# A change to a kernel

A Trainium2 kernel in Tile. Each change is traced through the code before it is run; then its result is given, and at the end why.

## The inputs

From the reference program:

~~~python
D_MODEL = 1024
BATCH = 1
SEQ = 256
DEPTH = 2
CHUNK = 64
HEAD_DIM = 64
N_HEADS_ATTN = 8
N_IDX_HEADS = 4
IDX_DIM = 64
TOPK_MAX = 256
Q_BLOCK = 64
N_HEADS_RET = 4
N_HEADS_MLSTM = 4
CONV_WIDTH = 4
ROPE_THETA = 10000.0
N_EXPERTS = 16
N_GROUPS = 4
EXPERTS_PER_GROUP = N_EXPERTS // N_GROUPS
TOP_K_EXPERTS = 2
D_FF_EXPERT = 256
LN_EPS = 1e-5
MIX_ATTN = N_HEADS_ATTN * HEAD_DIM
MIX_RET = N_HEADS_RET * HEAD_DIM
MIX_MLSTM = N_HEADS_MLSTM * HEAD_DIM
D_MIX = MIX_ATTN + MIX_RET + MIX_MLSTM
DEEPNORM_ALPHA = (2.0 * DEPTH) ** 0.25
DEEPNORM_BETA = (8.0 * DEPTH) ** -0.25
SPLIT_SIZES = (
    MIX_ATTN, MIX_ATTN, MIX_ATTN,
    N_IDX_HEADS * IDX_DIM, IDX_DIM, N_IDX_HEADS,
    MIX_RET, MIX_RET, MIX_RET, MIX_RET,
    MIX_MLSTM, MIX_MLSTM, MIX_MLSTM, MIX_MLSTM,
    N_HEADS_MLSTM, N_HEADS_MLSTM,
)
IN_PROJ_WIDTH = sum(SPLIT_SIZES)
SPLIT_OFFSETS = tuple(int(v) for v in np.cumsum((0,) + SPLIT_SIZES)[:-1])
SPLIT_POINTS = SPLIT_OFFSETS[1:]
~~~

The reference program's inputs, by name, type and shape:

~~~text
x: float32 [1, 256, 1024]
c: float32 [1, 1024]
positions: int32 [1, 256]
w_ada: float32 [2, 1024, 6144]
b_ada: float32 [2, 6144]
w_in: float32 [2, 1024, 3916]
i_bias: float32 [2, 4]
f_bias: float32 [2, 4]
conv_w: float32 [2, 4, 512]
conv_b: float32 [2, 512]
w_out: float32 [2, 1024, 1024]
ln_mix_g: float32 [2, 1024]
ln_mix_b: float32 [2, 1024]
w_router: float32 [1024, 16]
b_router: float32 [16]
w_gate: float32 [2, 16, 1024, 256]
w_up: float32 [2, 16, 1024, 256]
w_down: float32 [2, 16, 256, 1024]
ln_ffn_g: float32 [2, 1024]
ln_ffn_b: float32 [2, 1024]
~~~

## The kernel

This version passes the check below. Parts that the changes do not touch are left out, as marked.

~~~python
import math
from contextlib import ExitStack, nullcontext
import numpy as np
import concourse.bass as bass
import concourse.tile as tile
from concourse import mybir
from concourse.bass import ds
F32 = mybir.dt.float32
F32R = mybir.dt.float32r
BF = mybir.dt.bfloat16
I32 = mybir.dt.int32
U32 = mybir.dt.uint32
AF = mybir.ActivationFunctionType
OP = mybir.AluOpType
AX = mybir.AxisListType
P = 128
T = 256
D = 1024
KD = D // P
L = 2
E = 16
CAP = 64
EPS = 1e-5
ALPHA = (2.0 * L) ** 0.25
NEG = -1e30
HIDDEN = -3.0e38
TAKEN = -3.3e38
BEST = 3.0e38
WIDX = 332
WIN = (WIDX,) + (512,) * 7
AHEAD = 22
AHEAD_SPLIT = 400
NORM_FIRST = 4
DIRECT = 6
AHEADP = ((3, 5), (3, 5))
SP = ((3,), (3,))
DNS = ((7,), ())
LATE_ROWS = (False, True)
LATER = [{2: [(0, 5)], 6: [(0, 9), (1, 0), (1, 2)], 3: [(0, 6), (0, 7)], 5: [(0, 8)], 7: [(1, 3), (1, 1)], 1: [(0, 4)]}, {2: [(1, 5), (1, 8)], 6: [(1, 10), (1, 7), (1, 6)], 7: [(1, 9)]}]
EARLY = [[], [(1, 4)]]
LAST = [[(0, 10), (0, 11)], [(1, 11)]]
POOLED = [(1, 5), (0, 6), (0, 7)]
SLOT = {"ring": 1024, "X": 2048, "H": 2048, "O": 2048, "S": 2048, "P": 1024,
        "w": 512, "rope": 512, "sg": 512, "e": 512, "a": 512, "h": 256, "g0": 1024, "g1": 1024, "row": 1024}
BUFS = {"ring": 9, "X": 1, "H": 3, "O": 2, "S": 3, "P": 6,
        "w": 8, "rope": 4, "sg": 3, "e": 3, "a": 3, "h": 3, "g0": 1, "g1": 1, "row": 2}
BANKS = {"mm": 4, "s": 2, "t": 2}
PAR = {}
# ... lines 49 to 54 left out
NPAR = _n
W_OUT_ORDER = (6, 7, 4, 5, 0, 1, 2, 3)
class Stream:
    def __init__(self, nc, make, ahead):
        self.nc, self.make, self.ahead = nc, make, ahead
        self.src, self.index, self.tiles, self.at, self.stop = [], {}, {}, 0, None
    def add(self, key, ap, parts=4, tag="ring", which=None):
        n = ap.shape[-1] // parts
        for i in which or range(parts):
            self.index[key + (i,)] = len(self.src)
            self.src.append((key + (i,), ap[:, i * n:(i + 1) * n], tag))
    def advance(self, n):
        while self.at < min(n, len(self.src)):
            key, ap, tag = self.src[self.at]
            t = self.make(tag)
            w = ap.shape[-1]
            self.last = self.nc.sync.dma_start(t[:, :w], ap)
            self.tiles[key] = t
            self.at += 1
    def tile(self, key, k):
        if k == 0:
            self.two = self.get(key)
        return self.two
    def get(self, key):
        i = self.index[key]
        self.advance(min(i + 1 + self.ahead, self.stop or len(self.src)))
        return self.tiles.pop(key)
def trunk(tc, x_tok, x_chn, par, pos, rows, b_ada, w_ada, w_idx, w_in, w_out, w_gu, w_dn, out):
    with ExitStack() as ctx:
        _trunk(ctx, tc, x_tok, x_chn, par, pos, rows, b_ada, w_ada, w_idx, w_in, w_out, w_gu, w_dn, out)
def _trunk(ctx, tc, x_tok, x_chn, par, pos, rows, b_ada, w_ada, w_idx, w_in, w_out, w_gu, w_dn, out):
    nc = tc.nc
    V, A, G, PE = nc.vector, nc.scalar, nc.gpsimd, nc.tensor
    cst = ctx.enter_context(tc.tile_pool(name="cst", bufs=1))
    wk = ctx.enter_context(tc.tile_pool(name="wk", bufs=1))
    pools = {k: ctx.enter_context(tc.tile_pool(name="sb_" + k, bufs=n)) for k, n in BUFS.items()}
    banks = {k: ctx.enter_context(tc.tile_pool(name="ps_" + k, bufs=n, space=bass.MemoryType.PSUM)) for k, n in BANKS.items()}
    dram = ctx.enter_context(tc.tile_pool(name="dram", bufs=1, space=bass.MemoryType.DRAM))
    table = [dram.tile([DIRECT * P + 1, D], F32, name=f"table{l}") for l in range(L)]
    def ps(tag):
        return banks[tag].tile([P, 512], F32, name="ps_" + tag, tag=tag)
    def sb(tag, dt=F32):
        return pools[tag].tile([P, SLOT[tag]], dt, name="sb_" + tag, tag=tag)
    st = Stream(nc, sb, AHEAD)
    def chunk(l, n):
        return w_idx[l] if n == 0 else w_in[l, n - 1]
    def norm_rows(i):
        for j in range(2):
            st.add(("row", i, j), rows[2 * i + j, None, :].to_broadcast([P, D]), 1, "row")
    for l in range(L):
        if l == 0:
            st.add(("ada", l, 0), w_ada[l, 0])
            for i in range(4):
                if i < 3:
                    st.add(("ada", l, i + 1), w_ada[l, i + 1])
                for n in (0, 1):
                    st.add(("in", l, n), chunk(l, n), which=(i,))
        for la, na in EARLY[l]:
            st.add(("ada", la, na), w_ada[la, na])
        for n in range(8):
            if l or n > 1:
                st.add(("in", l, n), chunk(l, n))
            for la, na in LATER[l].get(n, ()):
                st.add(("ada", la, na), w_ada[la, na])
        norm_rows(2 * l)
        for n, which in ((0, (0, 1)), (1, (0, 1)), (0, (2,)), (1, (2,)), (0, (3,)), (1, (3,))):
            st.add(("out", l, n), w_out[l, n], which=which)
        for la, na in LAST[l]:
            st.add(("ada", la, na), w_ada[la, na])
        st.add(("gu", l, 0), w_gu[l, 0], 8, which=range(6))
        st.add(("dn", l, 0), w_dn[l, 0], 4, "P")
        st.add(("gu2", l, 1), w_gu[l, 1], 4, "S", range(2))
        st.add(("gu", l, 1), w_gu[l, 1], 8, which=(4, 5, 6))
        st.add(("dn", l, 1), w_dn[l, 1], 4, "P", (0, 1))
        st.add(("gu", l, 1), w_gu[l, 1], 8, "g0", which=(7,))
        st.add(("gu4", l, 0), w_gu[l, 0], 16, "w", range(12, 16))
        st.add(("gu2", l, 2), w_gu[l, 2], 4, "O", (0,))
        st.add(("gu", l, 2), w_gu[l, 2], 8, which=range(2, 6))
        st.add(("dn", l, 1), w_dn[l, 1], 4, "P", (2, 3))
        st.add(("gu", l, 2), w_gu[l, 2], 8, which=(6, 7))
        for p in range(2, E // 2):
            if p in SP[l]:
                st.add(("gu", l, p), w_gu[l, p], 8, which=range(2))
                st.add(("gu2", l, p), w_gu[l, p], 4, "S", (2,))
                st.add(("gu", l, p), w_gu[l, p], 8, which=(2, 3, 6, 7))
            elif p > 2:
                st.add(("gu", l, p), w_gu[l, p], 8)
            if p in DNS[l]:
                st.add(("dn", l, p), w_dn[l, p], 4, "P", (0, 1))
                st.add(("dn2", l, p), w_dn[l, p], 2, "S", (1,))
            else:
                st.add(("dn", l, p), w_dn[l, p], 4, "P")
            if p == 4:
                norm_rows(2 * l + 1)
    posi = cst.tile([P, 2], I32, name="posi")
    A.dma_start(posi, pos)
    pr = cst.tile([P, NPAR], F32, name="pr")
    nc.sync.dma_start(pr, par)
    xT = sb("H")
    st.advance(4)
    for i in range(4):
        nc.sync.dma_start(xT[:, i * 512:(i + 1) * 512], x_chn[:, i * 512:(i + 1) * 512])
        st.advance((8, 10, 12, 14)[i])
    def par_(k):
        return pr[:, PAR[k]]
    def act(o, i, f, bias=0.0, scale=1.0, accum=None):
        if accum is None:
            return A.activation(o, i, f, bias=bias, scale=scale)
        return A.activation(o, i, f, bias=bias, scale=scale, accum_out=accum)
    cact = cst.tile([P, KD], F32, name="cact")
    ce = cst.tile([P, 8], F32, name="ce")
# ... lines 166 to 170 left out
    rowz = cst.tile([P, 6, 256], F32, name="rowz")
# ... lines 172 to 176 left out
    bada = cst.tile([P, L, 8, 4], F32, name="bada")
    V.tensor_copy(bada, par_("bada").rearrange("p (l n j) -> p l n j", l=L, n=8))
    V.tensor_scalar(bada[:, :, :, 2:4], bada[:, :, :, 2:4], 1.0, None, op0=OP.add)
    ident = cst.tile([P, P], F32, name="ident")
# ... lines 181 to 183 left out
    ones = cst.tile([P, 1], F32, name="ones")
    V.memset(ones, 1.0)
    identb = cst.tile([P, P], BF, name="identb")
    V.tensor_copy(identb, ident)
    onesb = cst.tile([P, P], BF, name="onesb")
    V.memset(onesb, 1.0)
    blk = cst.tile([P, P], F32, name="blk")
# ... lines 191 to 193 left out
    cen = cst.tile([P, P], F32, name="cen")
    V.tensor_sub(cen, ident, blk)
    epsc = cst.tile([P, 1], F32, name="epsc")
    V.memset(epsc, EPS)
    unit = cst.tile([P, 2], F32, name="unit")
# ... lines 199 to 201 left out
    trin = cst.tile([P, P], BF, name="trin")
# ... lines 203 to 206 left out
    below = cst.tile([P, P], BF, name="below")
# ... lines 208 to 210 left out
    vis0 = cst.tile([P, 128], F32, name="vis0")
    V.memset(vis0, 0.0)
    V.memset(vis0[0:64, 64:128], HIDDEN)
    vis1 = cst.tile([P, 256], F32, name="vis1")
# ... lines 215 to 217 left out
    quad = cst.tile([P, 1], F32, name="quad")
    V.tensor_reduce(quad, ident.rearrange("p (g r) -> p g r", g=4)[:, :, 0], axis=AX.X, op=OP.add)
    sel16 = cst.tile([P, E], F32, name="sel16")
    V.tensor_reduce(sel16, ident.rearrange("p (g e) -> p e g", g=4)[:, 0:E, :], axis=AX.X, op=OP.add)
    iota64 = cst.tile([P, CAP], F32, name="iota64")
    G.iota(iota64, pattern=[[1, CAP]], base=1, channel_multiplier=0, allow_small_or_imprecise_dtypes=True)
    row0 = cst.tile([P, 2 * DIRECT], F32, name="row0")
    G.iota(row0, pattern=[[CAP, 2 * DIRECT]], base=0, channel_multiplier=0, allow_small_or_imprecise_dtypes=True)
    pidx = cst.tile([P, 1], F32, name="pidx")
    G.iota(pidx, pattern=[[0, 1]], base=1, channel_multiplier=1, allow_small_or_imprecise_dtypes=True)
    V.tensor_scalar(pidx[64:128, :], pidx[64:128, :], -64.0, None, op0=OP.add)
    hm = cst.tile([P, 4], F32, name="hm")
# ... lines 230 to 234 left out
    ropec = cst.tile([P, 2, 32], F32, name="ropec")
    ropes = cst.tile([P, 2, 32], F32, name="ropes")
    posf = cst.tile([P, 2], F32, name="posf")
    ang = sb("rope")[:, 0:64].rearrange("p (t f) -> p t f", t=2)
    kk = sb("rope")[:, 0:64].rearrange("p (t f) -> p t f", t=2)
# ... lines 240 to 243 left out
    MAGIC = 12582912.0
# ... lines 245 to 251 left out
    PI = 3.1415925
# ... lines 253 to 258 left out
    dec = cst.tile([P, 4, 256], F32, name="dec")
    rel = sb("e")[:, 0:256]
    G.iota(rel, pattern=[[1, 256]], base=0, channel_multiplier=-1, allow_small_or_imprecise_dtypes=True)
    lg8 = cst.tile([P, 1], F32, name="lg8")
# ... lines 263 to 269 left out
    identr = cst.tile([P, P], F32R, name="identr")
    V.tensor_copy(identr, ident)
    rankz = cst.tile([P, 256], BF, name="rankz")
# ... lines 273 to 279 left out
    modc = [cst.tile([P, 4, 8], F32, name=f"modc{l}") for l in range(L)]
    g1 = [[None, None] for _ in range(L)]
    def brow_of(l, n):
        half, kind = divmod(n, 6)
        r, c = divmod(4 * l + 2 * half + kind - 4, 3)
        return 32 * r + 32, brow[:, c, :]
    def ada_half(pa, l, n, i, bias=False):
        w = [st.get(("ada", l, n, i + j)) for j in range(2)]
        for g in range(4):
            k = 2 * i + g
            PE.matmul(pa[32 * g:32 * g + 32, :], cact[:, k:k + 1].to_broadcast([P, 32]), w[g // 2][:, (g % 2) * 512:(g % 2) * 512 + 512],
                      start=(i == 0), stop=(i == 2), tile_position=(0, 32 * g))
        if bias and i == 0:
            r, b = brow_of(l, n)
            PE.matmul(pa[0:32, :], ident[:, r:r + 1].to_broadcast([P, 32]), b, start=False, stop=False, tile_position=(0, 0))
    def ada_sums(l, n, tag, bias=False):
        pa = ps(tag)
        for i in (0, 2):
            ada_half(pa, l, n, i, bias)
        return pa
    def ada(l, n, tag="t"):
        a = sb("a")
        (V.tensor_copy if n < 4 and l == 0 else A.copy)(a, ada_sums(l, n, tag))
        modulation(l, n, a, quad, tag)
    pending = []
    def ada_pool(l, n):
        a = sb("a")
        for i in range(4):
            w = st.get(("ada", l, n, i))
            for j in range(2):
                k = 2 * i + j
                q = w[:, j * 512:(j + 1) * 512]
                o = a if k == 0 else q
                act(o, q, AF.Copy, scale=cact[:, k:k + 1])
                if k:
                    G.tensor_tensor(a, a, q, op=OP.add)
        return a
    def modulation(l, n, a, sel, tag, biased=False, after=None):
        half, kind = divmod(n, 6)
        pb = ps(tag)
        if kind > 3:
            kind -= 4
            if kind == 0:
                g1[l][half] = sb(f"g{half}")
            o = slice(kind * 512, kind * 512 + 512)
            if not biased:
                r, b = brow_of(l, n)
                V.tensor_tensor(a[r:r + 1, :], a[r:r + 1, :], b[r:r + 1, :], op=OP.add)
            with tc.issue_after(after.ins) if after else nullcontext():
                PE.matmul(pb, sel.to_broadcast([P, P]), a, start=True, stop=True)
            if half:
                act(g1[l][half][:, o], pb, AF.Identity, bias=unit[:, 0:1], scale=1.0 / ALPHA)
            else:
                act(g1[l][half][:, o], pb, AF.Identity, bias=ones)
        else:
            if sel is quad:
                for j in range(4):
                    PE.transpose(pb[:, j * P:(j + 1) * P], a[:, j * P:(j + 1) * P], ident)
                m = wk.tile([P, 4], F32, name="mod", tag="mod", bufs=2)
                V.tensor_reduce(m, pb.rearrange("p (j g r) -> p j g r", j=4, g=4)[:, :, :, 0], axis=AX.X, op=OP.add)
            else:
                m = pb[:, 0:4]
                for j in range(4):
                    PE.matmul(pb[:, j:j + 1], a[:, j * P:(j + 1) * P], sel, start=True, stop=True)
            V.tensor_tensor(modc[l][:, 2 * half:2 * half + 2, 2 * kind:2 * kind + 2], m.rearrange("p (s k) -> p s k", s=2),
                            bada[:, l, 4 * half + kind, :].rearrange("p (s k) -> p s k", s=2), op=OP.add)
    def split(hi, lo, src):
        A.copy(hi, src)
        V.tensor_tensor(lo, src, hi.bitcast(F32), op=OP.subtract)
    def wsplit(src, after=None):
        n = src.shape[-1]
        hi, lo = sb("w", F32R)[:, :n], sb("w", F32R)[:, :n]
        if after is not None:
            with tc.issue_after(normeda[min(after, 1)].ins):
                A.copy(hi, src)
            with tc.issue_after(normed.ins if after else lstat.last.ins):
                V.tensor_tensor(lo, src, hi.bitcast(F32), op=OP.subtract)
            return hi, lo
        with tc.high_priority(offset=AHEAD_SPLIT):
            split(hi, lo, src)
        return hi, lo
    def three(o, a, b, start, stop):
        PE.matmul(o, a[0], b[0], start=start, stop=False)
        PE.matmul(o, a[1], b[0], start=False, stop=False)
        return PE.matmul(o, a[0], b[1], start=False, stop=stop)
    def lstat(parts, eps=epsc):
        bs = wk.tile([P, 2, 6], F32, name="bs", tag="bs", bufs=2)
        for i, q in enumerate(parts):
            V.bn_stats(bs[:, i, :], q)
        mv = wk.tile([P, 2], F32, name="mv", tag="mv", bufs=2)
        lstat.last = V.bn_aggr(mv, bs)
        rs = wk.tile([P, 1], F32, name="rs", tag="rs", bufs=2)
        act(rs, mv[:, 1:2], AF.Ln, bias=eps)
        act(rs, rs, AF.Exp, scale=-0.5)
        return mv, rs
    def shift(m, rs):
        mr = wk.tile([P, 1], F32, name="mr", tag="mr", bufs=2)
        G.tensor_scalar(mr, m[:, 0:1], rs, -1.0, op0=OP.mult, op1=OP.mult)
        return mr
    def affine_rows(dst, xn, i, add=False):
        t = [st.get(("row", i, j, 0)) for j in range(2)]
        for c0 in (0, 512):
            for tt in range(2):
                o = slice(tt * D + c0, tt * D + c0 + 512)
                q = (xn if add else dst)[:, o]
                G.tensor_tensor(q, xn[:, o], t[0][:, c0:c0 + 512], op=OP.mult)
                G.tensor_tensor(q, q, t[1][:, c0:c0 + 512], op=OP.add)
                if add:
                    G.tensor_tensor(dst[:, o], dst[:, o], q, op=OP.add)
    def projections(l, hT, inputs=None):
        hv = [t.rearrange("p (k t) -> p k t", k=KD) for t in hT]
        def blocks(n, q=range(4)):
            for i in q:
                w = st.get(("in", l, n, i))
                for k in range(2):
                    yield 2 * i + k, w[:, k * WIN[n]:(k + 1) * WIN[n]]
        def rows_part(k, w, tiles, shared=False):
            for tt in range(2):
                three(tiles[tt], [h[:, k, tt * P:(tt + 1) * P] for h in hv], w, k == 0 and not (shared and tt),
                      k == KD - 1 and not (shared and tt == 0))
        def cols_part(k, w, tiles):
            for j, t in enumerate(tiles):
                three(t, [x[:, j * P:(j + 1) * P] for x in w], [h[:, k, :] for h in hv], k == 0 and j % 2 == 0,
                      k == KD - 1 and j % 2 == 1)
        def rows_proj(n, tiles):
            for k, w in blocks(n):
                rows_part(k, wsplit(w, k if n == 0 and k < NORM_FIRST else None), tiles)
            behind(n)
        def mixed_proj(n, rows, cols):
            for k, w in blocks(n):
                w = wsplit(w)
                rows_part(k, [x[:, 0:256] for x in w], rows, True)
                cols_part(k, [x[:, 256:512] for x in w], cols)
            behind(n)
        def behind(n):
            if l == 0 and n == 5:
                with tc.issue_after(st.last.ins):
                    nc.sync.dma_start(xres, x_tok)
            while pending:
                modulation(*pending.pop(0), ones, "t")
            for la, na in LATER[l].get(n, ()):
                if (la, na) in POOLED:
                    pending.append((la, na, ada_pool(la, na)))
                else:
                    ada(la, na)
        def rope(src, dst, nh, tt):
            cb = ropec[:, tt, None, :].to_broadcast([P, 2 * nh, 32])
            sn = ropes[:, tt, None, :].to_broadcast([P, 2 * nh, 32])
            r1, r2 = sb("rope"), sb("rope")
# ... lines 429 to 437 left out
        oT = [sb("O", F32R), sb("O", F32R)]
# ... lines 439 to 453 left out
        iwm = wk.tile([P, 2, 12], F32, name="iwm", tag="iwm")
        kq = sb("S")
# ... lines 456 to 460 left out
            iq = sb("rope")
# ... lines 462 to 470 left out
        for tt in range(2):
            n = P * (tt + 1)
            sc = wk.tile([P, n], F32, name=f"sc{tt}", tag=f"sc{tt}")
            rl = sb("P")[:, :4 * n].rearrange("p (h s) -> p h s", h=4)
# ... lines 475 to 483 left out
            m8 = wk.tile([P, 8], F32, name=f"m8{tt}", tag=f"m8{tt}")
# ... lines 485 to 490 left out
        aqT = sb("S")[:, 0:1024].rearrange("p (j t) -> p j t", j=4)
# ... lines 492 to 497 left out
                q = sb("rope")
# ... lines 499 to 504 left out
        pTs = [[sb("P")[:, 0:768].rearrange("p (h t) -> p h t", h=2) for _ in range(2)] for _ in range(2)]
        for tt in range(2):
            n = P * (tt + 1)
            per = 512 // n
            mx = wk.tile([P, 8], F32, name="mx", tag="mx", bufs=2)
            sm = wk.tile([P, 8], F32, name="sm", tag="sm", bufs=2)
# ... lines 511 to 517 left out
                    sg = sb("sg")
# ... lines 519 to 544 left out
        fx, fa, fs = (sb("rope")[0:4, 0:256] for _ in range(3))
# ... lines 546 to 561 left out
        acol = wk.tile([P, 2, 4], F32, name="acol", tag="acol")
        V.tensor_scalar(acol, pc[:, 0:256].rearrange("p (t h) -> p t h", t=2)[:, :, 0:4], lg8, None, op0=OP.add)
        wT = [sb("P")[:, 0:768].rearrange("p (h t) -> p h t", h=2) for _ in range(2)]
        wT = [wT[h // 2][:, h % 2, :] for h in range(4)]
        em = sb("sg")
# ... lines 567 to 584 left out
        cvs = sb("H").rearrange("p (i j t) -> p i j t", i=2, j=4)
        cv, sg = cvs[:, 0], cvs[:, 1]
        mq = sb("S")
# ... lines 588 to 591 left out
            def tap(i):
                o = PAR["conv_w"].start + l * 16 + j * 4 + i
                return pr[:, o:o + 1]
# ... lines 595 to 599 left out
        act(sg, cv, AF.Exp, scale=-1.0)
        act(sg, sg, AF.Ln, bias=ones)
        act(sg, sg, AF.Exp, scale=-1.0)
        V.tensor_tensor(mqk, sg, cv, op=OP.mult)
        def scores(q, k):
            for j in range(2):
                pq = [ps("s") for _ in range(2)]
                for k0, q0, o in ((0, 0, slice(0, 256)), (128, 128, slice(256, 384))):
                    for s, r in enumerate((slice(0, 64), slice(64, 128))):
                        PE.matmul(pq[s][:, o], k[r, j, k0:k0 + 128], q[r, j, q0:256], start=True, stop=True, tile_position=(64 * s, 0))
                for s in range(2):
                    yield 2 * j + s, pq[s]
# ... lines 612 to 622 left out
        def causal_out(o, lhs, rhs):
            for j in range(2):
                for c0, c1, r0, kt, a, b in ((0, 128, 0, 0, True, True), (128, 256, 128, 0, True, False), (128, 256, 256, 1, False, True)):
                    for s in range(2):
                        PE.matmul(o[s * 64:s * 64 + 64, j * 256 + c0:j * 256 + c1], lhs(kt, 2 * j + s),
                                  rhs[2 * j + s][:, r0:r0 + 128], start=a, stop=b, tile_position=(0, 64 * s))
# ... lines 629 to 640 left out
        PE.matmul(pcn, cen, em, start=True, stop=True)
        def head_rstd(src):
            sq = sb("e")
            act(sq, src, AF.Square)
            pvv = ps("s")
            PE.matmul(pvv, blk, sq, start=True, stop=True)
            act(sq, pvv, AF.Ln, bias=epsc)
            act(sq, sq, AF.Exp, scale=-0.5)
            return sq
        def out_split(o0, nb, src):
            hi, lo = (o[:, o0:o0 + nb, :] for o in ov)
            s3 = src.rearrange("p (k t) -> p k t", k=nb)
            A.copy(hi, s3)
            V.tensor_tensor(lo, s3, hi.bitcast(F32), op=OP.subtract)
# ... lines 655 to 659 left out
        rq = sb("S")
        rqk = rq[:, 0:1024].rearrange("p (h t) -> p h t", h=4)
        for tt in range(2):
            q = sb("rope")
# ... lines 664 to 668 left out
        sdb = sb("S")
# ... lines 670 to 678 left out
        for tt in range(2):
            v3 = pv[tt].rearrange("p (h d) -> p h d", h=4)
            mu = wk.tile([P, 4], F32, name="mu", tag="mu", bufs=2)
# ... lines 682 to 689 left out
        py = ps("s")
        causal_out(py, lambda kt, h: rv[:, kt, h * 64:(h + 1) * 64], sd)
        rstd = head_rstd(py)
        V.tensor_tensor(rstd, py, rstd, op=OP.mult)
# ... lines 694 to 697 left out
        av = sb("S")[:, 0:1024].rearrange("p (t d) -> p t d", t=2)
# ... lines 699 to 710 left out
    def residual(z, x, p, tt, n):
        o = slice(tt * D + n * 512, tt * D + n * 512 + 512)
        V.scalar_tensor_tensor(z[:, o], x[:, o], ALPHA, p[tt][n], op0=OP.mult, op1=OP.add)
        return z[:, o]
    def make_aff(gcol, bcol, sc, sh, name):
        gp = wk.tile([P, 8], F32, name=name + "g", tag=name + "g")
        bp = wk.tile([P, 8], F32, name=name + "b", tag=name + "b")
        V.tensor_tensor(gp, gcol, sc, op=OP.mult)
        V.tensor_tensor(bp, bcol, sc, op=OP.mult)
        V.tensor_tensor(bp, bp, sh, op=OP.add)
        return gp, bp
    def transposed(xn, tt, k):
        pt = ps("t")
        for j in range(4):
            PE.transpose(pt[:, j * P:(j + 1) * P], xn[:, tt * D + (k + j) * P:tt * D + (k + j + 1) * P], ident)
        return pt
    xn = None
    for l in range(L):
        sh, sc = modc[l][:, 0, :], modc[l][:, 1, :]
        hT = [sb("H", F32R), sb("H", F32R)]
        def inputs(i):
            ada(0, i)
            for k in (2 * i, 2 * i + 1):
                h = sb("h")
                V.tensor_scalar(h, xT[:, k * 256:(k + 1) * 256], sc[:, k:k + 1], sh[:, k:k + 1], op0=OP.mult, op1=OP.add)
                split(hT[0][:, k * 256:(k + 1) * 256], hT[1][:, k * 256:(k + 1) * 256], h)
        if l == 0:
            xres = sb("X")
        else:
# ... lines 740 to 759 left out
            for la, na in EARLY[l]:
                a = sb("a")
                with tc.issue_after(moved.ins):
                    A.copy(a, sums)
                modulation(la, na, a, quad, "t", True)
            xres = sb("X")
            affine_rows(xres, xn, 2 * l - 1)
        oT = projections(l, hT, inputs)
        while pending:
            modulation(*pending.pop(0), ones, "t")
        st.stop = st.index[("gu4", l, 0, 15)] + 1
        ov = [t.rearrange("p (k t) -> p k t", k=KD) for t in oT]
        pd = [[None, None], [None, None]]
        xn = z = sb("H")
        def out_part(tt, n, j, w):
            return three(pd[tt][n], [o[:, W_OUT_ORDER[j], tt * P:(tt + 1) * P] for o in ov], w, j == 0, j == KD - 1)
        def out_w(n, j):
            if j % 2 == 0:
                out_w.w = st.get(("out", l, n, j // 2))
                for i in range(2):
                    q = out_w.w[:, i * 512:(i + 1) * 512]
                    with tc.high_priority(offset=AHEAD_SPLIT):
                        G.tensor_tensor(q, q, g1[l][0][:, n * 512:(n + 1) * 512], op=OP.mult)
            return wsplit(out_w.w[:, (j % 2) * 512:(j % 2) * 512 + 512])
        for ns, js in (((0,), (0, 1, 2, 3)), ((1,), (0, 1, 2, 3)), ((0, 1), (4, 5))):
            for n in ns:
# ... lines 786 to 788 left out
                for j in js:
                    w = out_w(n, j)
                    for tt in range(2):
                        out_part(tt, n, j, w)
        ws = [(n, j, out_w(n, j)) for n in range(2) for j in (6, 7)]
        gp, bp = make_aff(par_("lnm_g")[:, l * 8:l * 8 + 8], par_("lnm_b")[:, l * 8:l * 8 + 8], modc[l][:, 3, :], modc[l][:, 2, :], "afff")
        wrg = wk.tile([P, KD, E], F32, name="wrg", tag="wrg")
        V.tensor_tensor(wrg, wr, gp[:, :, None].to_broadcast([P, KD, E]), op=OP.mult)
        pl = ps("s")
        for k in range(KD):
            PE.matmul(pl[:, 0:2 * E], bp[:, k:k + 1].to_broadcast([P, P]), wr[:, k, None, :].to_broadcast([P, 2, E]), start=(k == 0), stop=False)
        xh, xl = sb("H", F32R), sb("H", F32R)
        h2 = sb("O")
        h2v = h2.rearrange("p (t k x) -> p t k x", t=2, k=KD)
        last = None
        for tt in range(2):
            for n, j, w in ws:
# ... lines 806 to 827 left out
        sg = wk.tile([P, 2, E], F32, name="sig", tag="sig")
# ... lines 829 to 833 left out
        V.tensor_scalar(sg, sg, 1.0, None, op0=OP.add)
        V.reciprocal(sg, sg)
        bi = wk.tile([P, 2, E], F32, name="bi", tag="bi")
        V.tensor_tensor(bi, sg, par_("br")[:, None, :].to_broadcast([P, 2, E]), op=OP.add)
        b4 = bi.rearrange("p t (g x) -> p (t g) x", x=4)
        s6 = wk.tile([P, 8, 6], F32, name="s6", tag="s6")
# ... lines 840 to 843 left out
        gs = wk.tile([P, 2, 8], F32, name="gs", tag="gs")
        V.memset(gs, HIDDEN)
        V.tensor_reduce(gs[:, :, 0:4], s6.rearrange("p (t g) x -> p t g x", t=2), axis=AX.X, op=OP.max)
        top = wk.tile([P, 2, 8], F32, name="top", tag="top")
        V.memset(top, 3.0e38)
        cand = wk.tile([P, 2, E], F32, name="cand", tag="cand")
        sel = wk.tile([P, 2, E], F32, name="sel", tag="sel")
# ... lines 851 to 861 left out
        selb = wk.tile([P, 2, E], BF, name="selb", tag="selb")
        V.tensor_scalar(selb, cand, TAKEN, None, op0=OP.is_equal)
        V.tensor_scalar(sel, cand, TAKEN, None, op0=OP.is_equal)
        gate = wk.tile([P, 2, E], F32, name="gate", tag="gate")
        gsum = wk.tile([P, 2], F32, name="gsum", tag="gsum")
# ... lines 867 to 872 left out
        rank = wk.tile([P, 2, E], F32, name="rank", tag="rank")
        V.scalar_tensor_tensor(rank, pk[:, 0:2 * E].rearrange("p (t e) -> p t e", t=2), 1.0, sel, op0=OP.add, op1=OP.mult)
        most = wk.tile([P, 1], F32, name="most", tag="most")
        mosti = wk.tile([P, 1], I32, name="mosti", tag="mosti")
        V.tensor_reduce(most, pk[:, 2 * E:3 * E], axis=AX.X, op=OP.max)
        V.tensor_copy(mosti, most)
        oh = sb("O", F32R)
        ohv = oh.rearrange("p (t e s) -> p t e s", t=2, e=E)
        def one_hot(qs):
            for tt in range(2):
                for q in qs:
                    last = V.tensor_tensor(ohv[:, tt, 4 * q:4 * q + 4, :], iota64[:, None, :].to_broadcast([P, 4, CAP]),
                                    rank[:, tt, 4 * q:4 * q + 4, None].to_broadcast([P, 4, CAP]), op=OP.is_equal)
            return last
        one_hot((0,))
        V.tensor_tensor(gate, sg, sel, op=OP.mult)
        V.tensor_reduce(gsum, gate, axis=AX.X, op=OP.add)
        V.reciprocal(gsum, gsum)
        V.tensor_tensor(gate, gate, gsum[:, :, None].to_broadcast([P, 2, E]), op=OP.mult)
        count = nc.values_load(mosti[0:1, 0:1], min_val=0, max_val=T)
        xrow = sb("X")
        G.memset(xrow, 0.0)
        def overflow():
            fg = wk.tile([P, 2, E], F32, name="fg", tag="fg")
            V.tensor_scalar(fg, rank, float(CAP), None, op0=OP.is_gt)
            V.tensor_tensor(fg, fg, gate, op=OP.mult)
            fa = [[sb("a"), sb("a")], [sb("a"), sb("e")]]
            wt = [sb("w") for _ in range(4)]
            for k in range(KD):
                V.tensor_scalar(h2v[:, :, k, :], h2v[:, :, k, :], gp[:, k:k + 1], bp[:, k:k + 1], op0=OP.mult, op1=OP.add)
            for tt in range(2):
                for n in range(2):
                    V.memset(fa[tt][n], 0.0)
            with tc.For_i(0, E // 2, 1) as ip:
                for s in range(2):
                    pt = [ps("mm") for _ in range(2)]
                    for kh in range(2):
                        for k in range(4):
                            nc.sync.dma_start(wt[k], w_gu[l, ds(ip, 1), :, kh * 4096:(kh + 1) * 4096].rearrange("a p (q s k n) -> s q k (a p) n", q=2, s=2, k=2)[s, k // 2, k % 2])
                        for tt in range(2):
                            for k in range(4):
                                PE.matmul(pt[tt], h2v[:, tt, 4 * kh + k, :], wt[k],
                                          start=(kh == 0 and k == 0), stop=(kh == 1 and k == 3))
                    for k in range(4):
                        nc.sync.dma_start(wt[k], w_dn[l, ds(ip, 1)].rearrange("a p (n s k c) -> s n k (a p) c", n=2, s=2, k=2)[s, k // 2, k % 2])
                    for tt in range(2):
                        si = sb("rope")[:, 0:256]
                        act(si, pt[tt][:, 0:256], AF.Exp, scale=-1.0)
                        act(si, si, AF.Ln, bias=ones)
                        act(si, si, AF.Exp, scale=-1.0)
                        V.scalar_tensor_tensor(si, pt[tt][:, 0:256], fg[:, tt, s:s + 1], si, op0=OP.mult, op1=OP.mult)
                        V.tensor_tensor(si, pt[tt][:, 256:512], si, op=OP.mult)
                        ph = ps("t")
                        for j in range(2):
                            PE.transpose(ph[:, j * P:(j + 1) * P], si[:, j * P:(j + 1) * P], ident)
                        hd = sb("sg")[:, 0:256]
                        A.copy(hd, ph[:, 0:256])
                        for n in range(2):
                            po = ps("t")
                            for k in range(2):
                                PE.matmul(po, hd[:, k * P:(k + 1) * P], wt[2 * n + k],
                                          start=(k == 0), stop=(k == 1))
                            V.tensor_tensor(fa[tt][n], po, fa[tt][n], op=OP.add)
                nx = sb("e")[:, 0:2 * E].rearrange("p (t e) -> p t e", t=2)
                V.tensor_copy(nx, fg)
                V.tensor_copy(fg[:, :, 0:E - 2], nx[:, :, 2:E])
            for tt in range(2):
                for n in range(2):
                    o = slice(tt * D + n * 512, tt * D + (n + 1) * 512)
                    V.tensor_tensor(fa[tt][n], fa[tt][n], g1[l][1][:, n * 512:(n + 1) * 512], op=OP.mult)
                    V.tensor_tensor(xrow[:, o], fa[tt][n], xrow[:, o], op=OP.add)
        def gather(xg, q, k0):
# ... lines 945 to 951 left out
            for j in range(2):
# ... lines 953 to 956 left out
                else:
                    V.tensor_scalar(o, t, gp[:, k:k + 1], bp[:, k:k + 1], op0=OP.mult, op1=OP.add)
            return last
        xg = sb("S")
        gl = gather(xg, 0, 0)
        for (la, na), q in zip(LAST[l], pa):
            with tc.issue_after(ae.ins):
                a = sb("a")
                A.copy(a, q)
            modulation(la, na, a, quad, "mm", True, gl if na == 11 else None)
        with tc.If(count > CAP):
            overflow()
        st.stop = None
        hot = one_hot((1, 2, 3))
        prk = ps("t")
        for tt in range(2):
            PE.transpose(prk[0:E, tt * P:(tt + 1) * P], rank[:, tt, :], ident)
        V.tensor_copy(rankz[0:E, :], prk[0:E, 0:256])
        gx = wk.tile([P, 2, 8, 4], F32R, name="gx", tag="gx")
# ... lines 976 to 978 left out
        at = wk.tile([P, 2, 2 * DIRECT], F32, name="at", tag="at")
        has = wk.tile([P, 2, 2 * DIRECT], F32, name="has", tag="has")
        two = wk.tile([P, 2, 8], F32, name="two", tag="two")
        which = wk.tile([P, 2, 2], U32, name="which", tag="which")
# ... lines 983 to 989 left out
        def table_rows():
            for i in range(2):
                r = sb("H")
                for tt in range(2):
                    o = slice(tt * D, (tt + 1) * D)
                    G.indirect_dma_start(out=r[:, o], out_offset=None, in_=table[l],
                                         in_offset=bass.IndirectOffsetOnAxis(ap=which[:, tt, i:i + 1], axis=0),
                                         bounds_check=DIRECT * P, oob_is_err=False)
                    for c0 in (0, 512):
                        o = slice(tt * D + c0, tt * D + c0 + 512)
                        V.tensor_tensor(xrow[:, o], xrow[:, o], r[:, o], op=OP.add)
        def slot_gates():
            pgs = ps("t")
            for p in range(E // 2):
                for tt in range(2):
                    PE.matmul(pgs[:, 4 * p:4 * p + 4], oh[:, tt * D + p * P:tt * D + (p + 1) * P], gx[:, tt, p, :], start=(tt == 0), stop=(tt == 1))
            sgt = wk.tile([P, 8, 4], F32, name="sgt", tag="sgt")
            sgate = wk.tile([P, 8], F32, name="sgate", tag="sgate")
            V.tensor_tensor(sgt, pgs[:, 0:32].rearrange("p (x c) -> p x c", c=4), hm[:, None, :].to_broadcast([P, 8, 4]), op=OP.mult)
            V.tensor_reduce(sgate, sgt, axis=AX.X, op=OP.add)
            return sgate
        for p in range(E // 2):
            if l == L - 1 and p == 5:
                ends = [st.get(("row", 2 * L - 1, j, 0)) for j in range(2)]
            pgu = ps("s")
            if p and p % 2 == 0 and p - 1 not in AHEADP[l]:
                xg = sb("S")
            elif p % 2 == 0 and p:
                xg = xnext
            if p in AHEADP[l]:
                xnext = sb("S")
            order = (2, 3, 0, 1) if p == 1 else range(4)
            for i in order:
                if p == 0 and i or p and p % 2 == 0 and p - 1 not in AHEADP[l]:
                    gather(xg, p // 2, 2 * i)
                if p in AHEADP[l]:
                    gather(xnext, p // 2 + 1, 2 * i)
                if ("gu2", l, p, i) in st.index:
                    w = st.get(("gu2", l, p, i))
                    ws = [w[:, 0:1024], w[:, 1024:2048]]
                    ws = [[w[:, k * 512:(k + 1) * 512] for k in range(2)] for w in ws]
                elif p == 0 and i == 3:
                    ws = [[st.get(("gu4", l, p, 12 + 2 * s + k)) for k in range(2)] for s in range(2)]
                else:
                    ws = [st.get(("gu", l, p, 2 * i + s)) for s in range(2)]
                    ws = [[w[:, k * 512:(k + 1) * 512] for k in range(2)] for w in ws]
                for k in range(2):
                    for s in range(2):
                        c0 = (2 * i + k) * 256 + p % 2 * P + s * 64
                        PE.matmul(pgu[s * 64:s * 64 + 64, :], xg[:, c0:c0 + 64], ws[s][k],
                                  start=(i == order[0] and k == 0), stop=(i == order[3] and k == 1), tile_position=(0, 64 * s))
            if p == 0:
                sgate = slot_gates()
            if p == 1:
                with tc.issue_after(stored.ins):
                    affine_rows(xrow, xn, 2 * l, True)
            if p == DIRECT:
                py = [[ps("mm") for _ in range(2)] for _ in range(2)]
                table_rows()
            def slot_rows(pt):
                for s in range(2):
                    PE.matmul(pt[s * 64:s * 64 + 64, 256:512], identb[:, 2 * p + s:2 * p + s + 1].to_broadcast([P, 64]), rankz,
                              start=True, stop=True, tile_position=(0, 64 * s))
                ohT = sb("e", F32R)[:, 0:256]
                V.tensor_scalar(ohT, pt[:, 256:512], pidx, None, op0=OP.is_equal)
                return ohT
# ... lines 1056 to 1062 left out
            si = sb("rope")[:, 0:256]
# ... lines 1064 to 1068 left out
            for j in range(2):
                PE.transpose(pt[:, j * P:(j + 1) * P], si[:, j * P:(j + 1) * P], ident)
            hdT = sb("sg")[:, 0:256].rearrange("p (j t) -> p j t", j=2)
            A.copy(hdT, pt[:, 0:256].rearrange("p (j t) -> p j t", j=2))
            if late and p >= DIRECT:
                ohT = slot_rows(pt)
            for n in range(2):
                if ("dn2", l, p, n) in st.index:
                    wd = st.get(("dn2", l, p, n))
                    wd = [wd[:, 0:1024], wd[:, 1024:2048]]
                else:
                    wd = [st.get(("dn", l, p, 2 * n + s)) for s in range(2)]
                wd = [w.rearrange("p (k n) -> p k n", k=2) for w in wd]
                pyb = ps("t" if p >= DIRECT else "mm")
                for k in range(2):
                    for s in range(2):
                        PE.matmul(pyb[s * 64:s * 64 + 64, :], hdT[:, k, s * 64:s * 64 + 64], wd[s][:, k, :],
                                  start=(k == 0), stop=(k == 1), tile_position=(0, 64 * s))
                yg = sb("e")
                if p < DIRECT:
                    V.tensor_tensor(yg, pyb, g1[l][1][:, n * 512:(n + 1) * 512], op=OP.mult)
                    stored = G.dma_start(table[l][1 + p * P:1 + (p + 1) * P, n * 512:(n + 1) * 512], yg)
                    continue
                if p == E // 2 - 1 and n == 1:
                    parts = (yg,)
                else:
                    parts = sb("w", F32R), sb("w", F32R)
                with tc.high_priority(offset=AHEAD_SPLIT):
                    V.tensor_tensor(yg, pyb, g1[l][1][:, n * 512:(n + 1) * 512], op=OP.mult)
# ... lines 1098 to 1106 left out
                for tt in range(2):
                    for m, y in enumerate(parts):
                        o = ohT[:, tt * P:(tt + 1) * P]
                        tail = PE.matmul(py[tt][n], o if len(parts) == 2 else o.bitcast(F32), y, start=(p == DIRECT and m == 0), stop=(p == E // 2 - 1 and m == len(parts) - 1))
        xn = z = sb("H")
        if l < L - 1:
# ... lines 1113 to 1116 left out
                normed = V.tensor_scalar(xn[:, o], py[tt][0], m[:, 0:1], rs, op0=OP.subtract, op1=OP.mult)
                o = slice(tt * D + 512, tt * D + D)
                normeda = normeda[1:] + [act(xn[:, o], py[tt][1], AF.Identity, scale=rs, bias=shift(m, rs))]
    for tt in range(2):
        m, rs = lstat(py[tt], unit[:, 1:2])
        mr = shift(m, rs)
        for n in range(2):
            o = slice(tt * D + n * 512, tt * D + (n + 1) * 512)
            c = slice(n * 512, (n + 1) * 512)
            if n == 0:
                e = G if tt == 0 else V
                act(z[:, o], py[tt][n], AF.Identity, scale=rs, bias=mr)
                e.tensor_tensor(z[:, o], z[:, o], ends[0][:, c], op=OP.mult)
                e.tensor_tensor(z[:, o], z[:, o], ends[1][:, c], op=OP.add)
            else:
# ... lines 1132 to 1141 left out
    def cols(v, n):
        return v.reshape(-1, n, P).transpose(2, 0, 1).reshape(P, -1)
# ... lines 1144 to 1154 left out
    rows = []
# ... lines 1156 to 1173 left out
    gu = np.concatenate([a["w_gate"], a["w_up"]], -1)
# ... lines 1175 to 1177 left out
def kernel(**inputs):
    import concourse.bacc as _bacc
    from concourse.bass_utils import run_bass_kernel_spmd as _run
    nc = _bacc.Bacc("TRN2", target_bir_lowering=False, num_devices=1, dynamic_dma_scratch_size=1024)
    arrays = layout(**inputs)
    args = {k: nc.dram_tensor(k, v.shape, mybir.dt.from_np(v.dtype), kind="ExternalInput").ap() for k, v in arrays.items()}
    args["out"] = nc.dram_tensor("out", (P, 2 * D), F32, kind="ExternalOutput").ap()
    with tile.TileContext(nc, schedule_with_timeline_sim=True) as tc:
        trunk(tc, **args)
    r = _run(nc, [arrays], core_ids=[0])
    return np.ascontiguousarray(r.results[0]["out"].reshape(P, 2, D).transpose(1, 0, 2).reshape(1, T, D))
~~~

## The check

Each version is built for the chip and then run in the instruction-level simulator with its race detector on. The run must end, and the outputs must be finite and agree with the reference within bounds. A version can fail by a data race, a semaphore race, a deadlock, NaN or inf, wrong values, a read of memory that it has not written, or a refusal by the build. The simulator fills memory that was never written with NaN and refuses most reads of bytes that still belong to an earlier tile. Tile gives a tile its slot at its first write; tiles of one tag take their slots in the order in which the code first writes them, while other ready work may be reordered; a deadlock over slots is found when the kernel is built. The race detector takes semaphore waits and drains, with what follows from them, as order. Queue order serves between TensorE's matmuls and transposes, except in the row-tile case below; on another engine it does not order a compute instruction's write after an earlier compute instruction's read, whatever the distance. It also counts as data races, when nothing orders them, two engines on one PSUM bank and 32-partition quadrant, reads included; two matmuls from different row tiles of one tiling mode into one bank and quadrant; and two Pool instructions in which different Q7 cores both read or both write the same 16 partitions, the cores being counted from each operand's start partition. A wait on an engine's compute instruction covers its earlier compute instructions. Most reads of SBUF or PSUM bytes last written under another tensor's name are refused, padding included.

## Change 1, to the kernel above

~~~diff
--- before.py
+++ after.py
@@ -28,7 +28,7 @@
 BEST = 3.0e38
 WIDX = 332
 WIN = (WIDX,) + (512,) * 7
-AHEAD = 22
+AHEAD = 27
 AHEAD_SPLIT = 400
 NORM_FIRST = 4
 DIRECT = 6
@@ -42,7 +42,7 @@
 POOLED = [(1, 5), (0, 6), (0, 7)]
 SLOT = {"ring": 1024, "X": 2048, "H": 2048, "O": 2048, "S": 2048, "P": 1024,
         "w": 512, "rope": 512, "sg": 512, "e": 512, "a": 512, "h": 256, "g0": 1024, "g1": 1024, "row": 1024}
-BUFS = {"ring": 9, "X": 1, "H": 3, "O": 2, "S": 3, "P": 6,
+BUFS = {"ring": 10, "X": 1, "H": 3, "O": 2, "S": 3, "P": 6,
         "w": 8, "rope": 4, "sg": 3, "e": 3, "a": 3, "h": 3, "g0": 1, "g1": 1, "row": 2}
 BANKS = {"mm": 4, "s": 2, "t": 2}
 PAR = {}
@@ -114,6 +114,8 @@
         for n in range(8):
             if l or n > 1:
                 st.add(("in", l, n), chunk(l, n))
+            if l and n == 0:
+                norm_rows(2 * l - 1)
             for la, na in LATER[l].get(n, ()):
                 st.add(("ada", la, na), w_ada[la, na])
         norm_rows(2 * l)
@@ -124,14 +126,14 @@
         st.add(("gu", l, 0), w_gu[l, 0], 8, which=range(6))
         st.add(("dn", l, 0), w_dn[l, 0], 4, "P")
         st.add(("gu2", l, 1), w_gu[l, 1], 4, "S", range(2))
-        st.add(("gu", l, 1), w_gu[l, 1], 8, which=(4, 5, 6))
+        st.add(("gu", l, 1), w_gu[l, 1], 8, which=(4, 5, 6, 7))
         st.add(("dn", l, 1), w_dn[l, 1], 4, "P", (0, 1))
-        st.add(("gu", l, 1), w_gu[l, 1], 8, "g0", which=(7,))
+        st.add(("dn", l, 1), w_dn[l, 1], 4, "g0", (2,))
         st.add(("gu4", l, 0), w_gu[l, 0], 16, "w", range(12, 16))
+        st.add(("dn4", l, 1), w_dn[l, 1], 8, "w", (6, 7))
+        st.add(("gu4", l, 2), w_gu[l, 2], 16, "w", (14, 15))
         st.add(("gu2", l, 2), w_gu[l, 2], 4, "O", (0,))
-        st.add(("gu", l, 2), w_gu[l, 2], 8, which=range(2, 6))
-        st.add(("dn", l, 1), w_dn[l, 1], 4, "P", (2, 3))
-        st.add(("gu", l, 2), w_gu[l, 2], 8, which=(6, 7))
+        st.add(("gu", l, 2), w_gu[l, 2], 8, which=range(2, 7))
         for p in range(2, E // 2):
             if p in SP[l]:
                 st.add(("gu", l, p), w_gu[l, p], 8, which=range(2))
@@ -144,8 +146,7 @@
                 st.add(("dn2", l, p), w_dn[l, p], 2, "S", (1,))
             else:
                 st.add(("dn", l, p), w_dn[l, p], 4, "P")
-            if p == 4:
-                norm_rows(2 * l + 1)
+    norm_rows(2 * L - 1)
     posi = cst.tile([P, 2], I32, name="posi")
     A.dma_start(posi, pos)
     pr = cst.tile([P, NPAR], F32, name="pr")
@@ -767,7 +768,7 @@
         oT = projections(l, hT, inputs)
         while pending:
             modulation(*pending.pop(0), ones, "t")
-        st.stop = st.index[("gu4", l, 0, 15)] + 1
+        st.stop = st.index[("gu4", l, 2, 15)] + 1
         ov = [t.rearrange("p (k t) -> p k t", k=KD) for t in oT]
         pd = [[None, None], [None, None]]
         xn = z = sb("H")
@@ -897,7 +898,7 @@
             V.tensor_scalar(fg, rank, float(CAP), None, op0=OP.is_gt)
             V.tensor_tensor(fg, fg, gate, op=OP.mult)
             fa = [[sb("a"), sb("a")], [sb("a"), sb("e")]]
-            wt = [sb("w") for _ in range(4)]
+            wt = [sb("rope") for _ in range(4)]
             for k in range(KD):
                 V.tensor_scalar(h2v[:, :, k, :], h2v[:, :, k, :], gp[:, k:k + 1], bp[:, k:k + 1], op0=OP.mult, op1=OP.add)
             for tt in range(2):
@@ -916,7 +917,7 @@
                     for k in range(4):
                         nc.sync.dma_start(wt[k], w_dn[l, ds(ip, 1)].rearrange("a p (n s k c) -> s n k (a p) c", n=2, s=2, k=2)[s, k // 2, k % 2])
                     for tt in range(2):
-                        si = sb("rope")[:, 0:256]
+                        si = sb("h")
                         act(si, pt[tt][:, 0:256], AF.Exp, scale=-1.0)
                         act(si, si, AF.Ln, bias=ones)
                         act(si, si, AF.Exp, scale=-1.0)
@@ -925,7 +926,7 @@
                         ph = ps("t")
                         for j in range(2):
                             PE.transpose(ph[:, j * P:(j + 1) * P], si[:, j * P:(j + 1) * P], ident)
-                        hd = sb("sg")[:, 0:256]
+                        hd = sb("h")
                         A.copy(hd, ph[:, 0:256])
                         for n in range(2):
                             po = ps("t")
@@ -1008,9 +1009,13 @@
             V.tensor_tensor(sgt, pgs[:, 0:32].rearrange("p (x c) -> p x c", c=4), hm[:, None, :].to_broadcast([P, 8, 4]), op=OP.mult)
             V.tensor_reduce(sgate, sgt, axis=AX.X, op=OP.add)
             return sgate
+        def parts_of(key):
+            fine = (key[0] + "4",) + key[1:3]
+            if fine + (2 * key[3],) in st.index:
+                return [st.get(fine + (2 * key[3] + k,)) for k in range(2)]
+            w = st.get(key)
+            return [w[:, k * 512:(k + 1) * 512] for k in range(2)]
         for p in range(E // 2):
-            if l == L - 1 and p == 5:
-                ends = [st.get(("row", 2 * L - 1, j, 0)) for j in range(2)]
             pgu = ps("s")
             if p and p % 2 == 0 and p - 1 not in AHEADP[l]:
                 xg = sb("S")
@@ -1028,11 +1033,8 @@
                     w = st.get(("gu2", l, p, i))
                     ws = [w[:, 0:1024], w[:, 1024:2048]]
                     ws = [[w[:, k * 512:(k + 1) * 512] for k in range(2)] for w in ws]
-                elif p == 0 and i == 3:
-                    ws = [[st.get(("gu4", l, p, 12 + 2 * s + k)) for k in range(2)] for s in range(2)]
                 else:
-                    ws = [st.get(("gu", l, p, 2 * i + s)) for s in range(2)]
-                    ws = [[w[:, k * 512:(k + 1) * 512] for k in range(2)] for w in ws]
+                    ws = [parts_of(("gu", l, p, 2 * i + s)) for s in range(2)]
                 for k in range(2):
                     for s in range(2):
                         c0 = (2 * i + k) * 256 + p % 2 * P + s * 64
@@ -1076,13 +1078,13 @@
                 if ("dn2", l, p, n) in st.index:
                     wd = st.get(("dn2", l, p, n))
                     wd = [wd[:, 0:1024], wd[:, 1024:2048]]
+                    wd = [[w[:, k * 512:(k + 1) * 512] for k in range(2)] for w in wd]
                 else:
-                    wd = [st.get(("dn", l, p, 2 * n + s)) for s in range(2)]
-                wd = [w.rearrange("p (k n) -> p k n", k=2) for w in wd]
+                    wd = [parts_of(("dn", l, p, 2 * n + s)) for s in range(2)]
                 pyb = ps("t" if p >= DIRECT else "mm")
                 for k in range(2):
                     for s in range(2):
-                        PE.matmul(pyb[s * 64:s * 64 + 64, :], hdT[:, k, s * 64:s * 64 + 64], wd[s][:, k, :],
+                        PE.matmul(pyb[s * 64:s * 64 + 64, :], hdT[:, k, s * 64:s * 64 + 64], wd[s][k],
                                   start=(k == 0), stop=(k == 1), tile_position=(0, 64 * s))
                 yg = sb("e")
                 if p < DIRECT:
@@ -1117,6 +1119,7 @@
                 normed = V.tensor_scalar(xn[:, o], py[tt][0], m[:, 0:1], rs, op0=OP.subtract, op1=OP.mult)
                 o = slice(tt * D + 512, tt * D + D)
                 normeda = normeda[1:] + [act(xn[:, o], py[tt][1], AF.Identity, scale=rs, bias=shift(m, rs))]
+    ends = [st.get(("row", 2 * L - 1, j, 0)) for j in range(2)]
     for tt in range(2):
         m, rs = lstat(py[tt], unit[:, 1:2])
         mr = shift(m, rs)
~~~

### Trace

1. Hunks in order.
 - `AHEAD` 22 to 27: how far every `get` runs the stream.
 - `BUFS["ring"]` 9 to 10: 4096 B more per partition.
 - `norm_rows(2 * l - 1)` after `("in", 1, 0)`; tag `row`.
 - Expert stream: `gu(l,1)` part 7 to `ring`; `dn(l,1)` part 2 to `g0`; part 3 as `dn4` 6, 7 in `w`; `gu(l,2)` part 7 as `gu4` 14, 15 in `w`.
 - `norm_rows(2 * L - 1)` once, at the stream's end.
 - `st.stop` moved to `("gu4", l, 2, 15)`.
 - Overflow: `wt` to `rope`; `si`, `hd` to `h`.
 - `parts_of`, plain lists for `wd`, `ends` fetched after the layers.

2. Keys. `gu4` with 16 parts cuts w_gu (8192 columns) into 512: parts 14, 15 are columns 7168 to 8191, which is `gu` part 7. `dn4` with 8 parts cuts 4096 into 512: parts 6, 7 are `dn` part 3. `parts_of(("gu", l, 2, 7))` builds `("gu4", l, 2, 14)`, in the index, and fetches 14 and 15. For part 6 it asks for 12, not in the index at p = 2, so `gu` part 6 is fetched, which `range(2, 7)` adds. At p = 0, parts 6 and 7 give 12, 13 and 14, 15, as before. `("dn", l, 1, 2)` lies in a `g0` tile of 1024 columns. At p = 1, i = 3 finds parts 6 and 7 in `ring`. Every key popped is added once, and `wd[s][k]` names the same columns as `wd[s][:, k, :]`.

3. Space. Pools in bytes: ring 40960, X 8192, H 24576, O 16384, S 24576, P 24576, w 16384, rope 8192, sg, e and a 18432 together, h 3072, g0 and g1 8192, row 8192: 201728. Of 229376 this leaves 27648, less the 1024 scratch the kernel asks for. Printed constants: rowz 6144, dec 4096, vis0 and vis1 1536, ident, identr, blk, cen and rankz 2560, identb, onesb, trin and below 1024, rope tables 512, bada and modc 512, iota64 256, small ones below 400: about 17.0 KB. Printed `wk` tiles: sc0 and sc1 1536, wrg 512, gx 256, the rest near 3 KB. That leaves a few KB for `pr`, whose `NPAR` is not printed. The total cannot be formed; no refusal is shown.

4. Row tiles. Does row(1) still reach `affine_rows(xres, xn, 1)`? It is now behind EARLY (1,4), 4 ring tiles, and in(1,0), 4 ring tiles. Eight ring tiles fit in ten once the experts of layer 0 are consumed, so the row DMA does not wait on a projection that waits on it. The `row` slots were freed by `affine_rows(xrow, xn, 0, True)` at p = 1. Row(3) follows dn(1,7), with slots freed at p = 1 of layer 1, and `ends` comes before its readers. This closes.

5. Overflow. `wt` takes all four `rope` slots of 512 columns; `si` and `hd` are 256 columns in `h`, three slots. Nothing else printed inside `overflow` asks for `rope`. The move is needed, since all eight `w` slots now belong to the stream across the `If`. Closed.

6. What does the stream hold across the `If`? ring: gu0 6 + gu1 4 = 10 of 10. P: dn0 4 + dn1 2 = 6 of 6. S: gu2 2 + `xg` 1 = 3 of 3. g0: 1. w: 4 + 2 + 2 = 8 of 8. All fit, provided that nothing between the last `out_w` and p = 0 needs `w`.

7. When are the `w` entries emitted relative to the `wsplit` tiles? Numbers count from the first `out` entry. Layer 0: out 0-7, ada 8-15, gu0 16-21, dn0 22-25, gu2 26-27, gu1 28-31, dn1 32-33, g0 34, w 35-42, stop 43. The last `out_w` fetch is index 7: `advance(7 + 1 + 27)` = 35, entries 0-34. No `w` entry precedes a `wsplit`. The g0 entry 34 is emitted before the last multiplies by `g1[0][0]`, but they wait for nothing behind it. Layer 0 closes exactly.

8. Layer 1: `LAST[1]` has one item, so ada is 8-11, gu0 12-17, dn0 18-21, gu2 22-23, gu1 24-27, dn1 28-29, g0 30, w 31-38, stop 39. Fetch of 3: advance(31), none. Fetch of 4, in `out_w(0, 4)`: advance(32) writes entry 31, a `w` tile. Fetches 5, 6, 7 write 32, 33, 34. The stop at 39 does not prevent it. With the old numbers w began at 30 and fetch 7 gave advance(30): none.

9. Does that matter? First writes of `w` in code order: S0; pairs (0,4), (0,5); S1; pairs (1,4), (1,5); S2; pairs (0,6), (0,7); S3; pairs (1,6), (1,7). S0 to S3 are gu4(1,0) 12-15, read only by the matmuls of p = 0, i = 3, which need the router, which needs all of the out projection. So they keep 4 of 8 slots through it. `ws = [(n, j, out_w(n, j)) ...]` makes four pairs, 8 tiles, and `for tt in range(2): for n, j, w in ws:` reads all four at tt = 0 before reading any at tt = 1. In that order the live set is 4 + 8 = 12 for 8 slots: pair (1,6) waits for pair (0,6), whose last reader is at tt = 1, behind matmuls at tt = 0 that need pair (1,6).

10. Could reordering escape? The tt = 1 matmuls for (0,6) and (0,7) go to another PSUM tile and could be moved forward as ready work, freeing four slots. Lines 806 to 827, with `last` and possible ordering edges, are left out, so this cannot be excluded. A second link exists: S0's DMA is written after ring entries 24-27 on the sync queue. These need all ten ring slots free of out and ada tiles, and out entry 7 is freed only by the splits for (1,6) and (1,7), which stand behind S0 in tag order. Escape needs S0's DMA to move ahead of blocked ring DMAs as well. Both moves are required, the first of them already at pair (0,4).

11. S tag: in layer 1, ada (1,9) part 3 at index -3 gives advance(25), so gu2 22-23 take two `S` slots near the end of the projections. A later `av` still has the third. No fault is seen from printed lines.

12. Weighing. Keys, rows, overflow and the layer 0 window hold. Layer 1 places four long-lived `w` tiles ahead of splits that need all eight slots. In code order that is a slot cycle found at build; only reordering on two queues would undo it. The forecast is a deadlock, with real doubt because of the scheduler's freedom.

Verdict before the run: it deadlocks (chance of passing: 42 in 100).

### Result

The version deadlocked.

~~~text
DeadlockException: Deadlock detected!
Tile sb_X_5630 (needed by I-5631, InstMemset from kernel.py::895) is waiting for a slot of tag 'X' of pool 'sb_X' (bufs=1); all of that tag's slots are held by sb_X_3676.
Tile sb_row_6436 (needed by I-6437, InstDMACopy from kernel.py::71) is waiting for a slot of tag 'row' of pool 'sb_row' (bufs=2); all of that tag's slots are held by sb_row_4746, sb_row_4768.
Tile sb_P_5913 (needed by I-5914, InstDMACopy from kernel.py::71) is waiting for a slot of tag 'P' of pool 'sb_P' (bufs=6); all of that tag's slots are held by sb_P_5136, sb_P_5158, sb_P_5180, sb_P_5204, sb_P_5293, sb_P_5319.
Tile sb_w_5431 (needed by I-5433, InstTensorCopy from kernel.py::348) is waiting for a slot of tag 'w' of pool 'sb_w' (bufs=8); all of that tag's slots are held by sb_w_5367, sb_w_5391, sb_w_5415, sb_w_5419, sb_w_5420, sb_w_5423, sb_w_5424, sb_w_5427.
Tile sb_ring_5114 (needed by I-5115, InstDMACopy from kernel.py::71) is waiting for a slot of tag 'ring' of pool 'sb_ring' (bufs=10); all of that tag's slots are held by sb_ring_5008, sb_ring_5010, sb_ring_5024, sb_ring_5026, sb_ring_5032, sb_ring_5034, sb_ring_5051, sb_ring_5053, sb_ring_5059, sb_ring_5061.
If the tiles on a line above must be live at the same time, raise bufs= for their tag or give some of them another tag.
  line 1188, in kernel: with tile.TileContext(nc, schedule_with_timeline_sim=True) as tc:
~~~

## Trying a fix

Steps 8 and 9 hold: `sb_w_5367`, `5391`, `5415` and `5427` are gu4(1,0) parts 12 to 15, `5419` to `5424` pairs (0,6), (0,7), and `sb_w_5431` starts (1,6). The stop must keep `w` entries behind the last `wsplit`, then open.

~~~diff
--- before.py
+++ after.py
@@ -769,5 +769,5 @@
         while pending:
             modulation(*pending.pop(0), ones, "t")
-        st.stop = st.index[("gu4", l, 2, 15)] + 1
+        st.stop = st.index[("gu4", l, 0, 12)]
         ov = [t.rearrange("p (k t) -> p k t", k=KD) for t in oT]
         pd = [[None, None], [None, None]]
@@ -793,4 +793,5 @@
                         out_part(tt, n, j, w)
         ws = [(n, j, out_w(n, j)) for n in range(2) for j in (6, 7)]
+        st.stop = st.index[("gu4", l, 2, 15)] + 1
         gp, bp = make_aff(par_("lnm_g")[:, l * 8:l * 8 + 8], par_("lnm_b")[:, l * 8:l * 8 + 8], modc[l][:, 3, :], modc[l][:, 2, :], "afff")
         wrg = wk.tile([P, KD, E], F32, name="wrg", tag="wrg")
~~~

In layer 1 the stop is now 31 through the last `out_w`, so the four last pairs have all eight `w` slots. Layer 0 is unchanged, since its last such fetch already ended at 35. Afterwards the fetches of ada 8 to 11 reach 36 to 39, likely in left-out lines ahead of the `If`, and place all eight stream tiles. Space is unchanged. The risk is a hidden fault in the expert part of layer 1 or in the race check. Chance of passing: 85 in 100.

The patched version passed the check.

The patched version passed, so the cause in steps 8 and 9 is borne out, though it was not run on a chip. The patch cures the fault. Both edits ran together, so neither is proven alone. It gives up the early writes of entries 31 to 34 during the last out fetches of layer 1; `AHEAD = 27` and the larger ring stay. A smaller look-ahead in that window would be another place to mend.

## Why change 1 failed

The rule comes from the stated tile rules and the code: slots of tag `w` go by first write in code order, and a stream tile keeps its slot until its last reader. Before the change, the shorter look-ahead kept every `w` entry of the stream behind the last `wsplit` of the out projection. Why the `tt = 1` reads could not be ordered earlier lies in left-out lines.

On a chip. The build stops while the instructions are being ordered, so no program exists and nothing reaches a chip.

The trace in hindsight. The forecast was right. Steps 8 and 9 decided it, and their numbers recount correctly.

In step 10, "the first of them already at pair (0,4)" holds only for the sync DMA move, which is what pair (0,4) needs. The move that the step describes first concerns the `tt = 1` matmuls of (0,6) and (0,7). The message shows that the sync DMA move happened, since the first `gu4` tile holds a slot while `sb_ring_5114` still waits. The matmul move did not come about, so the cycle of step 9 closed. That part rested on left-out lines.

Step 3 left the space open. The patched version builds with the pool sizes of change 1, so they fit. It also keeps the row order, the overflow tags and `parts_of` as the change wrote them, and nothing shown speaks against steps 2, 4 and 5.

To carry over. When a prefetch distance grows or stream entries move in a kernel whose stream shares a tag with working tiles, compute for each layer which fetch writes the first shared-tag entry. Where that write comes before the first write of the last working tile, add the stream tiles that are written by then and still held to the working tiles that must be live with them, and compare the sum with the slots.
